# A change to a kernel

A Trainium2 kernel in raw Bass. Each change is traced through the code before it is run; then its result is given, and at the end why.

## The inputs

From the reference program:

~~~python
D_MODEL = 1024
BATCH = 1
SEQ = 256
DEPTH = 1
PLE_DIM = 256
EPS = 1e-6
ROPE_THETA = 10000.0
MOBA_HEADS = 8
MOBA_HEAD_DIM = 64
MOBA_BLOCK = 256
MOBA_TOPK = 3
MOBA_Q_CHUNK = 16
MOBA_WIDTH = MOBA_HEADS * MOBA_HEAD_DIM
MLA_HEADS = 8
MLA_Q_LORA = 256
MLA_KV_LORA = 128
MLA_NOPE_DIM = 64
MLA_ROPE_DIM = 32
MLA_V_DIM = 64
MLA_QK_DIM = MLA_NOPE_DIM + MLA_ROPE_DIM
MLA_WIDTH = MLA_HEADS * MLA_V_DIM
MLA_Q_BLOCK = 128
N_EXPERTS = 32
TOP_K = 4
D_EXPERT = 1024
SWIGLU_LIMIT = 7.0
SWIGLU_ALPHA = 1.702
EXPERT_ROW_BLOCK = 128
IN_SPLITS = (MOBA_WIDTH, MOBA_WIDTH, MOBA_WIDTH, MLA_Q_LORA, MLA_KV_LORA, MLA_ROPE_DIM, D_MODEL, D_MODEL)
D_IN = 3 * MOBA_WIDTH + MLA_Q_LORA + MLA_KV_LORA + MLA_ROPE_DIM + 2 * D_MODEL
CHUNK = 64
N_MEM = 256
MEM_HEADS = 4
MEM_HEAD_DIM = D_MODEL // MEM_HEADS
MIX_WIDTH = D_MODEL
HG_WIDTH = MIX_WIDTH // 2
HG_HEADS = 4
HG_HEAD_DIM = HG_WIDTH // HG_HEADS
SB_WIDTH = MIX_WIDTH - HG_WIDTH
SB_HEADS = 8
SB_BLOCK = 128
D_FF = 2816
def setup_inputs(seed=0):
    out = dict(first_inputs(seed))
    for name, value in second_inputs(seed + 1).items():
        if name != "x":
            out[name + "_2"] = value
    return out
def setup_inputs(seed=0):
    import zlib
    import numpy as np
    out = dict(_drawn_inputs(seed))
    spreads = {}
    factors = {'moba_q_norm': 3.197,
     'moba_k_norm': 4.007,
     'mla_q_lat_norm': 8.0,
     'mla_kv_lat_norm': 4.194,
     'mla_q_norm': 3.175,
     'mla_k_norm': 4.929,
     'b_gate_up': 8.0,
     'b_down': 8.0,
     'g_ple': 8.0,
     'ffn1_norm_2': 7.203,
     'mix_norm_2': 3.469,
     'hg_gnorm_2': 8.0,
     'sb_gnorm_2': 29.698,
     'mem_q_norm_2': 8.0,
     'mem_kv_norm_2': 8.0,
     'ffn2_norm_2': 22.838}
    for name, (base, spread) in spreads.items():
        noise = np.random.default_rng([zlib.crc32(name.encode()), seed]).standard_normal(out[name].shape)
        drawn = base * np.exp(spread * noise) if base else spread * noise
        out[name] = __import__('jax').numpy.asarray(drawn.astype(out[name].dtype))
    for name, factor in factors.items():
        out[name] = (out[name] * factor).astype(out[name].dtype)
    return out
~~~

## The kernel

This version passes the check below. Parts that the changes do not touch are left out, as marked.

~~~python
from contextlib import ExitStack
from typing import NamedTuple
import numpy as np
import concourse.bass as bass
from concourse import mybir
F32 = mybir.dt.float32
F32R = mybir.dt.float32r
BF16 = mybir.dt.bfloat16
I32 = mybir.dt.int32
ALU = mybir.AluOpType
ACT = mybir.ActivationFunctionType
AXX = mybir.AxisListType.X
S, D, EPS = 256, 1024, 1e-6
# ... lines 14 to 28 left out
    for half, cc, cs in ((32, C_RC, C_RS), (16, C_MC, C_MS)):
# ... lines 30 to 73 left out
class Plan:
    def __init__(self):
        self.parts, self.of = [], {}
        add = self.add
# ... lines 78 to 91 left out
        for e in range(NE + 1):
# ... lines 93 to 98 left out
            if e:
                add(("down", e - 1), [("w_down", 4 * k, 4, 0, 1024) for k in range(2)], e - 1, False)
# ... lines 101 to 110 left out
        for x, c0 in (("hv", 1024), ("hg", 1536)):
            add(x, [("w_in_2", 4 * i, 4, c0, 512) for i in range(2)])
# ... lines 113 to 118 left out
        self.ffn("ffn2")
        self.place()
    def add(self, key, parts, expert=-1, split=True):
        self.of[key] = [len(self.parts) + i for i in range(len(parts))]
        self.parts += [Part(name, expert, k0, k, c0, n, split) for name, k0, k, c0, n in parts]
    def ffn(self, f):
        for b in range(DFF // 256):
            for i, x in enumerate(("gate", "up")):
                self.add((f, x, b), [(f + "_w_gu_2", 0, 8, i * DFF + b * 256, 256)])
        for k in range(DFF // 256):
            self.add((f, "down", k), [(f + "_w_down_2", 2 * k, 2, 0, 1024)])
# ... lines 130 to 134 left out
    def place(self):
        first, crowded, behind = (self.of[k][0] for k in (("gate_up", 0), ("gate_up", CHECK), ("ple_gate", 0)))
        self.apart, self.aside = self.of["gate_up", 0][3], self.of["down", 0][0]
# ... lines 138 to 141 left out
        while i < len(self.parts):
# ... lines 143 to 156 left out
            for k, s in enumerate(slots):
# ... lines 158 to 167 left out
class Chunks:
    def __init__(self, chunks):
        self.chunks = chunks
    def __getitem__(self, at):
        p, k, cols = at
        return self.chunks[k][p, cols]
class Count:
    def __init__(self, name, sem, known):
        self.name, self.sem, self.known, self.new = name, sem, known, {}
        self.last = None
    def stage(self, name):
        self.at, self.n = self.sem(f"{self.name}_{name}_done"), 0
    def now(self, *keys):
        self.n += 1
        for k in keys:
            assert k not in self.new, k
            self.new[k] = (self.at, self.n)
        self.last = self.at, self.n
        return self.at, 1
# ... lines 187 to 197 left out
def build(nc, d, out, known):
    plan = Plan()
    parts, of = plan.parts, plan.of
    with ExitStack() as ctx:
# ... lines 202 to 207 left out
        def place(name, n, *types):
            o = at[0]
            at[0] += -(-4 * n // 64) * 64
            return [nc.alloc_sbuf_tensor_at(f"{name}{i}", [128, n * 2 if t == BF16 else n], t, offset=o)
                    for i, t in enumerate(types)]
# ... lines 213 to 215 left out
        (x_t,) = place("xres", 2 * D, F32)
# ... lines 217 to 228 left out
        PS = ctx.enter_context(nc.psum_tensor("PS", [128, 8, 512], F32))
# ... lines 230 to 237 left out
        def W(o, *shape):
            return view(Wt, o, shape)
# ... lines 240 to 255 left out
        def rows(w, k0, nk, c0, n):
            return w[k0 * 128:(k0 + nk) * 128, c0:c0 + n].rearrange("(k p) n -> p k n", p=128)
        stat_at = [0]
        def stats(n):
            o = stat_at[0]
            stat_at[0] += n
            assert stat_at[0] <= 640
            return stat[:, o:o + n]
# ... lines 264 to 271 left out
        def raw_chunk(i, kk):
            if i == plan.apart:
                return (W(6144, 2048), W(10240, 2048))[kk]
            return chunks(raw(i), i)[:, kk, :]
        def down_half(i, kk, dh):
            if i == plan.aside:
                return aside[kk][dh]
            return chunks(raw(i), i)[:, kk, dh * 512:(dh + 1) * 512]
        def hi(i):
            return held(ring_r, i, SLOT // 2)
        def lo(i):
            return held(ring_r, i, 0)
        aside = [[v[:, 0:512], v[:, 512:1024]] for v in (cst[:, C_HM:C_HM + 1024], W(12288, 1024), W(14336, 1024))]
        aside.append([more_t[:, 0:512], W(21632, 512)])
        def chunks(v, i):
            return v.rearrange("p (k n) -> p k n", k=parts[i].k)
        pe, act, dve, pool = (Count(n, sem, known.get(n)) for n in ("pe", "act", "dve", "pool"))
        def ready(i):
            if not parts[i].split:
                return in_memory(i)
            return (dve if plan.on_vector(i) else pool)["lo", i]
        (x_in0, x_in1, id_in, colv_in, rowv_in, tables_in, hm_in, bgu_in, bd_in, wr_in, p_in, mem_in, final_in, out_done) = (
# ... lines 294 to 299 left out
        tail = of["down", NE - 1][1]
# ... lines 301 to 307 left out
        xs = W(12096, 2, D)
        rx = stats(2)
# ... lines 310 to 332 left out
        ss_a, ss_l, ss_b = stats(32), stats(4), stats(32)
        ss_q, ss_k = ss_b[:, 0:16], ss_b[:, 16:32]
        mx_s, sm_s = {n: stats(16) for n in ("moba", "mla")}, {n: stats(16) for n in ("moba", "mla")}
        rq = stats(16)
        table_out, tables_out = stats(1), stats(12)
        SUMS = {n: stats(4) for n in ("out", "after", "ple", "mix", "mem", "ffn2", "final")}
        ss_of = {n: stats(2) for n in ("out", "after", "mem_s", "ple", "mix", "mem", "ffn2", "final")}
        hT32 = W(18240, 8, 256)
        hnl, hnh, rn = R32(0, 2, D), R32(2048, 2, D), ss_of["out"]
# ... lines 342 to 356 left out
        m8, nmx, sm_r = W(R0 + 400, 2, 8), stats(2), stats(2)
# ... lines 358 to 360 left out
        cs = stats(2)
# ... lines 362 to 375 left out
        normed = W(0, 2, D)
        KT, VM = 19968, 17920
        kT, vm = W(KT, 8, 256), W(VM, 2, 1024)
        mem, mem_sq = W(14336, D), W(KT, D)
# ... lines 380 to 384 left out
        hT = (R32(6144, 22, 256), R32(6144 + 5632, 22, 256))
# ... lines 386 to 407 left out
        lb, om, mxx, eb = stats(4), stats(4), stats(4), stats(4)
        ss_hg, ss_sb = stats(8), stats(16)
# ... lines 410 to 414 left out
        mixed = W(2048, 2, D)
        SBS = 64 ** -0.5
# ... lines 417 to 423 left out
        def pair(bp):
            return PS[:, bp:bp + 2, :].rearrange("p b (j t) -> p (b j) t", j=4)
        def hm(n):
            return bc(C(C_HM + n * 128, 128), [128, 8, 128], 1)
        def sb_bank(g):
            return 6 if g % 2 else 2
        def sb_views(g):
            return (W(768 * (g % 2), 2, 384), W(15360 + 768 * (g % 2), 2, 384),
                    PS[:, sb_bank(g):sb_bank(g) + 2, 0:384])
        m_qT, m_P, m_PT = W(10240, 8, 256), W(12288, 8, 256), W(14336, 2, 4, 256)
        oT = (R32(4096, 8, 256), R32(6144, 8, 256))
# ... lines 435 to 440 stand in the diff
        def moba_k(h, k0, k1):
            return qkTa[(h % 2) * 64:(h % 2) * 64 + 64, 4 + h // 2, k0:k1]
        def mla_q(h, q):
            return qkT[0:96, h, q * 128:(q + 1) * 128]
        def mla_k(h, k0, k1):
            return qkT[0:96, 8 + h, k0:k1]
        def tensor(e):
            def idle_products(bank, n):
                for _ in range(n):
                    e.matmul(PS[:, bank, :], notb[:, :], bc(notb[:, :], [128, 4, 128], 1), start=True, stop=True,
                             skip_group_check=True)
            def turn_pair(src, c0, m, bank, key):
                for c in range(m):
                    for h in range(2):
                        o = PS[:, bank, c * 256 + h * 128:c * 256 + h * 128 + 128]
                        t = e.transpose(o, src[:, h, (c0 + c) * 128:(c0 + c + 1) * 128], ident)
                t.then_inc(*pe.now(key))
            def tok(lT, of_w, h, o, key, chunk=None, nk=8):
                kper = nk // len(of_w)
                hs = slice(h * 128, (h + 1) * 128)
                for k in range(nk):
                    i, kk = of_w[k // kper], k % kper
                    if h == 0 and kk == 0:
                        e.wait_ge(*ready(i))
                    if chunk is not None and k % 2 == 0:
                        e.wait_ge(*dve[chunk, k // 2])
                    whi, wlo = chunks(hi(i), i), chunks(lo(i), i)
# ... lines 468 to 471 left out
            def tok_part(lT, of_w, part, h, o, key, waits=()):
                i, hs = of_w[part], slice(h * 128, (h + 1) * 128)
                nk = parts[i].k
                if h == 0 and i > 1:
                    e.wait_ge(*ready(i))
                whi, wlo = chunks(hi(i), i), chunks(lo(i), i)
                for kk in range(nk):
# ... lines 479 to 481 left out
                    if h == 0 and i in (0, 1):
                        e.wait_ge(*dve["lo", i, kk])
# ... lines 484 to 488 left out
            def feat(rT, i, bank, key, chunk=None):
                e.wait_ge(*ready(i))
                whi, wlo = chunks(hi(i), i), chunks(lo(i), i)
# ... lines 492 to 500 left out
            def feat_halves(rT, i, bank, key, chunk=None):
                e.wait_ge(*ready(i))
                whi, wlo = chunks(hi(i), i), chunks(lo(i), i)
# ... lines 504 to 521 left out
            def tok_both(lT, i, bank, key):
                e.wait_ge(*ready(i))
                whi, wlo = chunks(hi(i), i), chunks(lo(i), i)
# ... lines 525 to 532 left out
            def small(lT, nk, i, n0, n, h, o, key, last):
                e.wait_ge(*ready(i))
                w = chunks(raw(i), i)
# ... lines 536 to 539 left out
            def half_feat(rT, i, bank, kh, key, chunk=None):
                if kh == 0:
                    e.wait_ge(*ready(i))
                whi, wlo = chunks(hi(i), i), chunks(lo(i), i)
# ... lines 544 to 553 left out
            def into(name, base, key, rT, two, last, rsb):
# ... lines 555 to 572 left out
                for h in range(2):
                    t = e.matmul(PS[:, rsb, h * 128:(h + 1) * 128], ss_of[name][:, h:h + 1].to_broadcast([128, 128]), ident,
# ... lines 575 to 612 left out
            for h, x_in in enumerate((x_in0, x_in1)):
# ... lines 614 to 720 left out
            def logits(k):
                e.wait_ge(*(dve if k // 2 % 2 else act)["hT", k // 2, k % 2])
# ... lines 723 to 738 left out
            def biases(n):
                one_e = selb[0:96, n:n + 1].to_broadcast([96, 64])
                for bank, c0 in ((bank_g(n), 0), (bank_u(n), DE)):
                    for hf in range(2):
                        e.matmul(PS[hf * 64:hf * 64 + 64, bank, :], one_e, bgub[0:96, c0 + hf * 512:c0 + hf * 512 + 512],
                                 start=True, stop=False, skip_group_check=True)
            for i in range(4):
                e.wait_ge(*(dve if i % 2 else act)["hT", i, 1])
# ... lines 747 to 759 left out
            def gather(g, i, bank):
                for c in range(2):
                    for h in range(2):
                        if c == 0:
                            e.wait_ge(*dve["PG", g, h])
                        for z, half in enumerate((hnh, hnl)):
                            t = e.matmul(PS[:, bank, c * 256:(c + 1) * 256], half[:, h, 256 * i + c:256 * i + 256:2],
# ... lines 767 to 790 left out
            def gate_up(n):
# ... lines 792 to 800 left out
                for kp in range(4):
                    if n == 0 and kp < 3:
                        e.wait_ge(*dve["hnl", 1, min(kp + 1, 2)])
# ... lines 804 to 812 left out
                    e.wait_ge(*ready(w))
                    if i == 0:
                        e.wait_ge(*dve["XG", g, kp])
# ... lines 816 to 822 left out
                    t.then_inc(*pe.now(("w", w), *([("gu", n)] if kp == 3 else [])))
# ... lines 824 to 848 left out
            def down(n):
                for kp in range(2):
# ... lines 851 to 853 left out
                    if w != tail:
                        e.wait_ge(*ready(w))
                    for kk in range(4):
                        if w == tail:
                            e.wait_ge(*((tail_in[kk], 16) if kk < 3 else ready(w)))
                        for dh in range(2):
                            t = e.matmul(PS[dh * 64:dh * 64 + 64, BDN, :], HT[:, kk, kp * 64:kp * 64 + 64],
                                         down_half(w, kk, dh), start=kp == 0 and kk == 0,
                                         stop=kp == 1 and kk == 3, skip_group_check=True)
                    t.then_inc(*pe.now(("w", w), *([("dn", n)] if kp == 1 else [])))
            def combine(n):
                e.wait_ge(*dve["YR", n])
                for half in (YRh, YRl):
                    for h in range(2):
                        for dh in range(2):
                            p0 = dh * 64
                            t = e.matmul(PS[:, BY + 2 * h + dh, :], PW[n % 2][p0:p0 + 64, h * 128:(h + 1) * 128],
                                         half[p0:p0 + 64, :], start=False, stop=False, skip_group_check=True)
                t.then_inc(*pe.now(("comb", n)))
            def combine_last():
# ... lines 874 to 876 left out
                for dh in range(2):
                    for h in range(2):
                        p0 = dh * 64
                        for half in (YRh, YRl):
                            t = e.matmul(PS[:, BY + 2 * h + dh, :], PW[n % 2][p0:p0 + 64, h * 128:(h + 1) * 128],
                                         half[p0:p0 + 64, :], start=False, stop=half is YRl, skip_group_check=True)
# ... lines 883 to 906 left out
            def crowded():
# ... lines 908 to 912 left out
                with e.If(most > CAP):
                    for c in range(8):
                        for h in range(2):
                            o = PS[:, 4 + c // 2, (c % 2) * 256 + h * 128:(c % 2) * 256 + h * 128 + 128]
                            for half in (hnh, hnl):
                                m = e.matmul(o, half[:, h, c * 128:(c + 1) * 128].bitcast(F32), ident, start=half is hnh,
                                             stop=half is hnl, skip_group_check=True)
# ... lines 920 to 929 left out
            for n in range(NE):
# ... lines 931 to 943 left out
                if n:
# ... lines 945 to 948 left out
                    down(n - 1)
# ... lines 950 to 966 left out
            down(NE - 1)
# ... lines 968 to 986 left out
            def ffn(f, xT):
                for blk in range(1, 11):
                    for x in ("gate", "up"):
                        if blk == 1 and x == "up":
                            e.wait_ge(*dve[f + "N", 3])
                        if blk == 2 and x == "up":
                            e.wait_ge(*act[f, "silu", 0])
                            e.wait_ge(*dve[f, "hT", 0])
                        if blk > 2:
                            e.wait_ge(*(act[f, "silu", blk - 2] if x == "gate" else dve[f, "hT", blk - 2]))
                        feat_halves(xT, of[f, x, blk][0], ffn_bank(x, blk), (f, x, blk),
                                    f + "N" if blk == 1 and x == "gate" else None)
                e.wait_ge(*dve[f, "hT", 9])
                e.wait_ge(*act[f, "silu", 10])
                for kp in range(9):
                    w = of[f, "down", kp][0]
                    e.wait_ge(*ready(w))
                    e.wait_ge(*dve[f, "hT", kp])
                    for kk, h in ((0, 0), (0, 1), (1, 0), (1, 1)):
                        c, hs = 2 * kp + kk, slice(h * 128, (h + 1) * 128)
                        for q, (z, half) in enumerate(((0, hi(w)), (0, lo(w)), (1, hi(w)))):
                            for nb in range(2):
                                t = e.matmul(PS[:, 4 + 2 * h + nb, :], hT[z][:, c, hs],
                                             chunks(half, w)[:, kk, nb * 512:(nb + 1) * 512], start=c == 0 and q == 0,
                                             stop=False, skip_group_check=True)
                    t.then_inc(*pe.now(("w", w)))
            def ffn_last(f, h, nb, end=False):
                hs = slice(h * 128, (h + 1) * 128)
                for kp in (9, 10):
                    w = of[f, "down", kp][0]
                    if h + nb == 0:
                        e.wait_ge(*ready(w))
                        e.wait_ge(*dve[f, "hT", kp])
                    for kk in range(2):
                        for z, half in ((0, hi(w)), (0, lo(w)), (1, hi(w))):
                            t = e.matmul(PS[:, 4 + 2 * h + nb, :], hT[z][:, 2 * kp + kk, hs],
                                         chunks(half, w)[:, kk, nb * 512:(nb + 1) * 512], start=False,
                                         stop=kp == 10 and kk == 1 and z == 1, skip_group_check=True)
                    if end and kp == 9:
                        t.then_inc(*pe.now(("w", w)))
                t.then_inc(*pe.now((f, "down", h, nb), *([("w", w)] if end else [])))
            def ffn_two(f):
                return [(of[f, x, 0][0], i, (f, x, 0)) for i, x in enumerate(("gate", "up"))]
# ... lines 1030 to 1032 left out
            for nb, h in ((0, 0), (0, 1), (1, 0)):
                ffn_last("ffn1", h, nb)
            into("mix", 0, "mixT", mix_xT, [(of["qf", 2 + c][0], 4 + c, ("qf", 2 + c)) for c in range(2)],
                 lambda: ffn_last("ffn1", 1, 1, True), 7)
# ... lines 1037 to 1139 left out
            def out_product(kh, nb, h):
                w = of["out2", kh][nb]
                if h == 0:
                    e.wait_ge(*ready(w))
                hs, o = slice(h * 128, (h + 1) * 128), PS[:, 4 + 2 * nb + h, :]
                for kk in range(4):
# ... lines 1146 to 1148 left out
                    whi, wlo = chunks(hi(w), w), chunks(lo(w), w)
# ... lines 1150 to 1197 left out
            mem_values(0)
            mem_turn(2)
            mem_values(1)
            mem_turn(3)
            mem_values(2)
            mem_values(3)
            def mem_out(b, h):
                tok(oT, of["mem_o", b], h, PS[:, 2 * b + h, :], ("mem_o", b, h), "oT" if b + h == 0 else None)
            for b, h in ((0, 0), (0, 1), (1, 0)):
                mem_out(b, h)
            into("ffn2", 4, "ffn2T", xT, ffn_two("ffn2"), lambda: mem_out(1, 1), 2)
# ... lines 1209 to 1216 stand in the diff
                while made[0] <= i:
                    j = made[0]
                    made[0] += 1
                    if parts[j].split:
                        e.wait_ge(*in_memory(j))
                        e.copy(hi(j), raw(j)).then_inc(*act.now(("hi", j)))
            def turned(dst, i, bank, name, from_t, key):
                e.wait_ge(*pe[from_t])
                for c in range(2):
                    t = e.activation(dst[0][:, 2 * i + c, :], PS[:, bank, c * 256:(c + 1) * 256], ACT.Identity,
                                     scale=gain(name, 2 * i + c))
                    t.then_inc(*act.now((key, i, c)))
            def squares(name, h, nb, junk=None):
                e.wait_ge(*dve["x_" + name, h, nb])
                e.activation((normed if junk is None else junk)[:, h, nb * 512:(nb + 1) * 512], x[:, h, nb * 512:(nb + 1) * 512], ACT.Square,
                             accum_out=SUMS[name][:, 2 * h + nb:2 * h + nb + 1]).then_inc(*act.now(("sq_" + name, h, nb)))
            def root(name, h, ss):
                e.wait_ge(*dve["ms_" + name, h])
                e.activation(ss[:, h:h + 1], ss[:, h:h + 1], ACT.Sqrt).then_inc(*act.now(("root_" + name, h)))
            def exps(a, scale):
                e.wait_ge(*dve[a, "max1"])
                for o in range(8):
                    e.activation(P1[:, o, :], s1[:, o, :], ACT.Exp, bias=mx_s[a][:, o:o + 1], scale=scale if a == "moba" else rq[:, o:o + 1],
                                 accum_out=sm_s[a][:, o:o + 1]).then_inc(*act.now((a, "exp1", o)))
                e.wait_ge(*dve[a, "max0"])
                for o in range(8):
                    e.activation(P0[:, o, :], s0[:, o, :], ACT.Exp, bias=mx_s[a][:, 8 + o:9 + o], scale=scale if a == "moba" else rq[:, 8 + o:9 + o],
                                 accum_out=sm_s[a][:, 8 + o:9 + o]).then_inc(*act.now((a, "exp0", o)))
# ... lines 1245 to 1259 left out
            def squares_x(h, x_in):
                e.wait_ge(x_in, 16)
                e.activation(xs[:, h, :], x[:, h, :], ACT.Square,
                             accum_out=rx[:, h:h + 1]).then_inc(*act.now(("sq_xs", h)))
            def times_rx(o, ps, h, key):
                e.activation(o, ps, ACT.Identity, scale=rx[:, h:h + 1]).then_inc(*act.now(key))
# ... lines 1266 to 1270 left out
            def hi_chunks(i):
                for k in range(parts[i].k):
# ... lines 1273 to 1276 left out
                    e.copy(chunks(hi(i), i)[:, k, :], chunks(raw(i), i)[:, k, :]).then_inc(*act.now(("hi", i, k)))
# ... lines 1278 to 1284 left out
            e.activation(rx, rx, ACT.Sqrt).then_inc(*act.now("root_x"))
# ... lines 1286 to 1292 left out
            e.activation(W(SC, 32, 64), qk3, ACT.Square).then_inc(*act.now("sq_a"))
            hi_to(7)
            e.wait_ge(*dve["ms_a"])
            e.activation(ss_a, ss_a, ACT.Sqrt).then_inc(*act.now("root_a"))
# ... lines 1297 to 1302 left out
            for i, (c0, c1) in enumerate(((0, 256), (256, 384))):
                for h in range(2):
                    e.activation(lat[:, h, c0:c1], cc[:, h, c0:c1], ACT.Square,
                                 accum_out=ss_l[:, 2 * i + h:2 * i + h + 1]).then_inc(*act.now(("sq_l", i, h)))
            for i in range(2):
                e.wait_ge(*dve["ms_l", i])
                e.activation(ss_l[:, 2 * i:2 * i + 2], ss_l[:, 2 * i:2 * i + 2], ACT.Sqrt).then_inc(*act.now(("root_l", i)))
# ... lines 1310 to 1314 left out
            for h in range(2):
                e.wait_ge(*pe["gate", 0, h])
                e.activation(gates[:, h, 0:512], PS[:, 6 + h, :], ACT.Sigmoid,
                             scale=rx[:, h:h + 1]).then_inc(*act.now(("gate", 0, h)))
# ... lines 1319 to 1329 left out
            e.activation(W(SC, 16, 96), qb, ACT.Square).then_inc(*act.now("sq_qb"))
            hi_to(15)
            e.wait_ge(*dve["k_pe"])
            e.activation(W(SC + 1536, 16, 96), kb, ACT.Square).then_inc(*act.now("sq_kb"))
# ... lines 1334 to 1338 left out
            e.activation(ss_b, ss_b, ACT.Sqrt).then_inc(*act.now("root_b"))
            for h in range(2):
                e.wait_ge(*pe["gate", 2, h])
                e.activation(gates[:, h, 1024:1536], PS[:, 6 + h, :], ACT.Sigmoid,
                             scale=rx[:, h:h + 1]).then_inc(*act.now(("gate", 2, h)))
# ... lines 1344 to 1374 left out
            e.activation(table_out, ident[:, 0:1], ACT.Sqrt).then_inc(*act.now("table0"))
# ... lines 1376 to 1378 left out
            for h in range(2):
                squares("out", h, 0)
            e.wait_ge(*dve["bias_2", "rest"])
            e.copy(bgub[64:96, :], bgu[64:96, :]).then_inc(*act.now(("bias_2", 64)))
            def x_chunks(i):
                e.wait_ge(*pe["x_t", i])
                for c in range(2):
                    e.activation(hT32[:, 2 * i + c, :], PS[:, 4 + i, c * 256:c * 256 + 256], ACT.Identity,
                                 scale=gain("g_ffn", 2 * i + c)).then_inc(*act.now(("hT", i, c)))
            squares("out", 0, 1)
            x_chunks(0)
            squares("out", 1, 1)
            act.stage("experts")
            e.wait_ge(*dve["ms_out"])
            e.activation(rn, rn, ACT.Sqrt).then_inc(*act.now("root_out"))
            x_chunks(2)
            e.wait_ge(*dve["factor_out"])
            for h in range(2):
                e.activation(hnh[:, h, :], x[:, h, :], ACT.Identity, scale=rn[:, h:h + 1]).then_inc(*act.now(("hnh", h)))
# ... lines 1398 to 1408 left out
            def spilled(n):
                e.wait_ge(o_go["act"], 1)
                e.sem_clear(o_go["act"])
                for j in range(8):
                    e.wait_ge(o_v, 2 + 5 * j + 1)
                    e.activation(osg, ogm, ACT.Sigmoid, scale=1.702).then_inc(o_a, 1)
# ... lines 1415 to 1422 left out
            def memory_norm(h):
                e.wait_ge(mem_in, 16 * (h + 1))
                e.wait_ge(*dve["crowded"])
                e.activation(mem_sq, mem, ACT.Square, accum_out=ss_of["mem_s"][:, h:h + 1]).then_inc(*act.now(("sq_mem_s", h)))
                root("mem_s", h, ss_of["mem_s"])
            def beside(n):
                if n in MEM_T:
                    j = MEM_T.index(n)
                    e.wait_ge(*pe["beside", n])
                    for c in range(4):
                        k = 4 * (j % 2) + c
                        t = e.activation(mT[0][:, k, (j // 2) * 128:(j // 2) * 128 + 128], PS[:, BM, c * 128:(c + 1) * 128],
                                         ACT.Identity, scale=gain("mem_kv_norm_2", k))
# ... lines 1436 to 1450 left out
            for n in range(NE):
# ... lines 1452 to 1457 left out
                e.activation(sg, gm, ACT.Sigmoid, scale=1.702).then_inc(*act.now(("sg", n)))
# ... lines 1459 to 1480 left out
            rp = ss_of["after"]
            for nb in range(2):
                for h in range(2):
                    squares("after", h, nb, W(2048, 2, D))
            e.wait_ge(*dve["ms_after"])
            e.activation(rp, rp, ACT.Sqrt).then_inc(*act.now("root_after"))
            hi_to(of["ple_gate", 1][1])
            e.wait_ge(*dve["factor_after"])
            def ple_gate(b, h):
                e.wait_ge(*pe["ple", b, h])
                e.activation(PS[:, 2 * b + h, :], PS[:, 2 * b + h, :], ACT.Sigmoid,
                             scale=rp[:, h:h + 1]).then_inc(*act.now(("ple", b, h)))
            def factor_root(name):
                e.wait_ge(*dve["ms_" + name])
                e.activation(ss_of[name], ss_of[name], ACT.Sqrt).then_inc(*act.now("root_" + name))
# ... lines 1496 to 1507 left out
            for h in range(2):
                squares("ple", h, 0)
# ... lines 1510 to 1513 left out
            squares("ple", 0, 1)
            ple_gate(1, 1)
            e.activation(table_out, ident[:, 0:1], ACT.Sqrt).then_inc(*act.now("table2"))
            squares("ple", 1, 1)
# ... lines 1518 to 1523 left out
            def ffn(f):
                for blk in range(11):
# ... lines 1526 to 1540 left out
                    e.copy(hT[0][:, 2 * blk:2 * blk + 2, :],
                           two(PS[:, 1, :]) if blk == 0 else ffn_halves("up", blk)[0]).then_inc(*act.now((f, "hT", blk)))
                if f == "ffn1":
# ... lines 1544 to 1546 left out
                    e.activation(notb[:, :], nge, ACT.Identity, scale=1e30).then_inc(*act.now("notb"))
                e.activation(table_out, ident[:, 0:1], ACT.Sqrt).then_inc(*act.now(f + "_table"))
                for kp in range(11):
                    hi_to(min(of[f, "down", kp][0] + 3, len(parts) - 1))
            act.stage("ffn1")
            ffn("ffn1")
            for h in range(2):
                squares("mix", h, 0)
            for i in range(2):
                turned(mix_xT, i, i, "mix_norm_2", ("mixT", i), "mixT")
            for h in range(2):
                squares("mix", h, 1)
# ... lines 1559 to 1572 left out
            def sq_copy(c, bank):
                e.wait_ge(*pe["sqk", c])
                e.activation(sq_[:, 2 * c:2 * c + 2, :], PS[:, bank, :].rearrange("p (c t) -> p c t", c=2), ACT.Identity,
                             scale=SBS).then_inc(*act.now(("sqk", c)))
# ... lines 1577 to 1585 left out
            def sb_exp(g):
# ... lines 1587 to 1592 left out
                e.activation(l, l, ACT.Exp, scale=-1.0).then_inc(*act.now(("sb_exp", g)))
# ... lines 1594 to 1664 left out
            e.activation(W(EEO, 16, 64), so16, ACT.Square).then_inc(*act.now("sq_sb"))
            table(ACT.Sqrt, "table_sqrt")
            hi_to(of["out2", 0][0])
            e.wait_ge(*dve["ms_sb"])
            e.activation(ss_sb, ss_sb, ACT.Sqrt).then_inc(*act.now("root_sb"))
            table(ACT.Silu, "table_silu2")
            tok_copy("hg", 1)
            table(ACT.Sqrt, "table_sqrt2")
# ... lines 1673 to 1675 left out
            e.activation(W(EO, 8, 128), PS[:, 0:2, :].rearrange("p h (g d) -> p (h g) d", g=4),
                         ACT.Square).then_inc(*act.now("sq_hg"))
            e.wait_ge(*dve["ms_hg"])
            e.activation(ss_hg, ss_hg, ACT.Sqrt).then_inc(*act.now("root_hg"))
# ... lines 1680 to 1683 left out
            for h in range(2):
                squares("mem", h, 0)
            for i in range(2):
                turned(oT, i, i, "mem_q_norm_2", ("mem_qT", i), "mem_qT")
            for h in range(2):
                squares("mem", h, 1)
# ... lines 1690 to 1695 left out
            def mem_exps(hd):
                e.wait_ge(*dve["mem_max", hd])
                for h in range(2):
                    e.activation(m_P[:, 2 * hd + h, :], m_s[:, 2 * hd + h, :], ACT.Exp, bias=m_mx[hd][:, h:h + 1], scale=m_scale,
                                 accum_out=m_sm[hd][:, h:h + 1]).then_inc(*act.now(("mem_exp", hd, h)))
# ... lines 1701 to 1720 left out
            table(ACT.Sqrt, "table4")
            hi_to(of["mem_o", 1][1] + 1)
            for h in range(2):
                squares("ffn2", h, 0)
            for i in range(2):
                turned(xT, i, 4 + i, "ffn2_norm_2", ("ffn2T", i), "ffn2T")
            hi_to(of["mem_o", 1][1] + 2)
            for h in range(2):
                squares("ffn2", h, 1)
            factor_root("ffn2")
            for i in (2, 3):
                turned(xT, i, 4 + i, "ffn2_norm_2", ("ffn2T", i), "ffn2T")
            hi_to(of["mem_o", 1][1] + 4)
            factor_row("ffn2", 2)
            renormed("ffn2", 4, xT2)
# ... lines 1736 to 1744 stand in the diff
                while made[0] <= i:
                    j = made[0]
                    made[0] += 1
                    if parts[j].split and plan.on_vector(j):
                        e.wait_ge(*act["hi", j])
                        e.tensor_tensor(lo(j), raw(j), hi(j).bitcast(F32), ALU.subtract).then_inc(*dve.now(("lo", j)))
            def turned(dst, i, bank, name, key):
                e.wait_ge(*act[key, i, 1])
                for c in range(2):
                    t = e.scalar_tensor_tensor(out=dst[1][:, 2 * i + c, :], in0=PS[:, bank, c * 256:(c + 1) * 256],
# ... lines 1755 to 1761 left out
            def mean_square(ss, n, key):
                e.tensor_scalar(ss, ss, 1.0 / n, EPS, ALU.mult, ALU.add).then_inc(*dve.now(key))
            def inverse(ss, root):
                e.wait_ge(*act[root])
                e.reciprocal(ss, ss).then_inc(*dve.now(("inv", root)))
                e.wait_ge(*dve.last)
            def normalize(name, h, ss, src, dst, key, sums=None):
                if sums is None:
                    e.wait_ge(*act["sq_" + name, h])
                else:
                    e.wait_ge(*act["sq_" + sums, h, 1])
                    e.tensor_tensor(ss[:, h:h + 1], SUMS[sums][:, 2 * h:2 * h + 1], SUMS[sums][:, 2 * h + 1:2 * h + 2],
                                    ALU.add).then_inc(*dve.now(("sum_" + name, h)))
                    e.wait_ge(*dve.last)
                mean_square(ss[:, h:h + 1], D, ("ms_" + name, h))
                inverse(ss[:, h:h + 1], ("root_" + name, h))
                e.tensor_scalar(dst[:, h, :], src[:, h, :], ss[:, h:h + 1], None, ALU.mult).then_inc(*dve.now((key, h)))
            def head_squares(ss, v, g, dd, o, key):
# ... lines 1780 to 1782 left out
                e.tensor_reduce(ss, sq, AXX, ALU.add).then_inc(*dve.now((key, "sum")))
# ... lines 1784 to 1793 left out
            def masked_max(a, scale):
# ... lines 1795 to 1797 left out
                for n, part, of_part, c0 in (("1", s1[:, :, 128:256], s1, 0), ("0", s0, s0, 8)):
                    e.tensor_tensor(part, part, cm, ALU.add).then_inc(*dve.now((a, "mask" + n)))
                    e.wait_ge(*dve.last)
                    e.tensor_reduce(mx[:, c0:c0 + 8], of_part, AXX, ALU.max).then_inc(*dve.now((a, "top" + n)))
                    e.wait_ge(*dve.last)
                    m = mx[:, c0:c0 + 8]
                    if a == "moba":
                        t = e.tensor_scalar(m, m, -scale, None, ALU.mult)
                    else:
                        t = e.scalar_tensor_tensor(out=m, in0=m, scalar=-1.0, in1=rq[:, c0:c0 + 8], op0=ALU.mult, op1=ALU.mult)
                    t.then_inc(*dve.now((a, "max" + n)))
            def token_factor(rn, sums, key):
                e.tensor_tensor(rn, sums[:, 0:4:2], sums[:, 1:4:2], ALU.add).then_inc(*dve.now("sum_" + key))
                e.wait_ge(*dve.last)
                mean_square(rn, D, "ms_" + key)
                e.wait_ge(*act["root_" + key])
                e.reciprocal(rn, rn).then_inc(*dve.now("factor_" + key))
            def probs(a, n):
                c0, p = (0, P1) if n else (8, P0)
                sm = sm_s[a][:, c0:c0 + 8]
                e.wait_ge(*act[a, f"exp{n}", 7])
                e.reciprocal(sm, sm).then_inc(*dve.now((a, "inv", n)))
# ... lines 1820 to 1832 left out
            def lo_chunks(i):
                for k in range(parts[i].k):
                    e.wait_ge(*act["hi", i, k])
                    e.tensor_tensor(chunks(lo(i), i)[:, k, :], chunks(raw(i), i)[:, k, :], chunks(hi(i), i)[:, k, :].bitcast(F32),
                                    ALU.subtract).then_inc(*dve.now(("lo", i, k)))
# ... lines 1838 to 1843 left out
            mean_square(rx, D, "ms_x")
            e.wait_ge(*act["root_x"])
            e.reciprocal(rx, rx).then_inc(*dve.now("rx"))
# ... lines 1847 to 1850 left out
            mean_square(ss_a, 64, "ms_a")
            lo_to(7)
            inverse(ss_a, "root_a")
# ... lines 1854 to 1861 left out
            for i, (n, last) in enumerate(((256, 1), (128, 1))):
                e.wait_ge(*act["sq_l", i, 1])
                mean_square(ss_l[:, 2 * i:2 * i + 2], n, ("ms_l", i))
            lo_to(8)
            for i in range(2):
                inverse(ss_l[:, 2 * i:2 * i + 2], ("root_l", i))
            for h in range(2):
                for i, (c0, c1) in enumerate(((0, 256), (256, 384))):
                    t = e.tensor_scalar(lat[:, h, c0:c1], cc[:, h, c0:c1], ss_l[:, 2 * i + h:2 * i + h + 1], None, ALU.mult)
# ... lines 1871 to 1908 left out
            mean_square(ss_b, 96, "ms_b")
# ... lines 1910 to 1915 left out
            inverse(ss_b, "root_b")
# ... lines 1917 to 1968 left out
            def residual(name, h, nb, bank, key, scale=None):
                e.wait_ge(*pe[key])
                o = x[:, h, nb * 512:(nb + 1) * 512]
                if scale is None:
                    t = e.tensor_tensor(o, PS[:, bank, :], o, ALU.add)
                else:
                    t = e.scalar_tensor_tensor(out=o, in0=PS[:, bank, :], scalar=scale, in1=o, op0=ALU.mult, op1=ALU.add)
# ... lines 1976 to 1984 left out
            def x_chunks(i):
                e.wait_ge(*pe["x_t", i])
                for c in range(2):
                    e.tensor_scalar(hT32[:, 2 * i + c, :], PS[:, 4 + i, c * 256:c * 256 + 256], gain("g_ffn", 2 * i + c), None,
                                    ALU.mult).then_inc(*dve.now(("hT", i, c)))
# ... lines 1990 to 1995 left out
            token_factor(rn, SUMS["out"], "out")
            x_chunks(3)
            def normed_rest(h, part):
                c0, c1 = ((0, 256), (256, 512), (512, D))[part]
                e.wait_ge(*act["hnh", h])
                e.scalar_tensor_tensor(out=hnl[:, h, c0:c1], in0=x[:, h, c0:c1], scalar=rn[:, h:h + 1],
                                       in1=hnh[:, h, c0:c1].bitcast(F32), op0=ALU.mult,
# ... lines 2003 to 2079 left out
            def memory_norm(h):
                ss = ss_of["mem_s"][:, h:h + 1]
                e.wait_ge(*act["sq_mem_s", h])
                mean_square(ss, D, ("ms_mem_s", h))
                inverse(ss, ("root_mem_s", h))
                e.tensor_scalar(mem, mem, ss, None, ALU.mult).then_inc(*dve.now(("mem_n", h)))
# ... lines 2086 to 2111 left out
            e.reciprocal(sm_r, sm_r).then_inc(*dve.now("coef_i"))
# ... lines 2113 to 2116 left out
            for z, v in enumerate((coef, c_rest, c_rest)):
# ... lines 2118 to 2167 left out
            token_factor(ss_of["after"], SUMS["after"], "after")
# ... lines 2169 to 2175 left out
            def factor(name):
                e.wait_ge(*act["sq_" + name, 1, 1])
                token_factor(ss_of[name], SUMS[name], name)
# ... lines 2179 to 2209 left out
            def lower_bound():
# ... lines 2211 to 2217 left out
                e.reciprocal(eb, eb).then_inc(*dve.now("lb_inv"))
# ... lines 2219 to 2222 left out
            def ffn(f):
                for blk in range(11):
# ... lines 2225 to 2243 left out
                    e.wait_ge(*act[f, "hT", blk])
                    e.wait_ge(*dve.last)
                    hv, lv = (z[:, 2 * blk:2 * blk + 2, :] for z in hT)
                    e.tensor_tensor(lv, u, hv.bitcast(F32), ALU.subtract).then_inc(*dve.now((f, "hT", blk)))
                if f == "ffn1":
                    lower_bound()
                for kp in range(9):
                    lo_to(min(of[f, "down", kp][0] + 3, len(parts) - 1))
                lo_to(min(of[f, "down", 10][0] + 2, len(parts) - 1))
            def ffn_out(f, after, h, nb):
                residual(after, h, nb, 4 + 2 * h + nb, (f, "down", h, nb), 0.5)
            dve.stage("ffn1")
            ffn("ffn1")
            for nb, h in ((0, 0), (0, 1), (1, 0)):
                ffn_out("ffn1", "mix", h, nb)
            for i in range(2):
                turned(mix_xT, i, i, "mix_norm_2", "mixT")
            ffn_out("ffn1", "mix", 1, 1)
# ... lines 2262 to 2369 left out
            def out_norm(what, v, ss, s2, dst, dd, key):
                e.wait_ge(*act["sq_" + what])
                e.tensor_reduce(ss, s2, AXX, ALU.add).then_inc(*dve.now("sum_" + what))
                e.wait_ge(*dve.last)
                mean_square(ss, dd, "ms_" + what)
                inverse(ss, "root_" + what)
                e.tensor_tensor(dst, v, bc(ss, [128, 1024 // dd, dd], 2), ALU.mult).then_inc(*dve.now(key))
# ... lines 2377 to 2408 left out
            def mem_probs(hd):
                P = m_P[:, 2 * hd:2 * hd + 2, :]
                e.wait_ge(*act["mem_exp", hd, 1])
                e.reciprocal(m_sm[hd], m_sm[hd]).then_inc(*dve.now(("mem_inv", hd)))
# ... lines 2413 to 2437 left out
            for h in range(2):
                residual("ffn2", h, 0, h, ("mem_o", 0, h))
            lo_to(of["mem_o", 1][1] + 1)
            residual("ffn2", 0, 1, 2, ("mem_o", 1, 0))
            for i in range(2):
                turned(xT, i, 4 + i, "ffn2_norm_2", "ffn2T")
            residual("ffn2", 1, 1, 3, ("mem_o", 1, 1))
            lo_to(of["mem_o", 1][1] + 2)
            factor("ffn2")
            for i in (2, 3):
                turned(xT, i, 4 + i, "ffn2_norm_2", "ffn2T")
            lo_to(of["mem_o", 1][1] + 3)
            renormed("ffn2", 4, "ffn2_norm_2", xT2, "ffn2N")
            dve.stage("ffn2")
# ... lines 2452 to 2468 stand in the diff
                while made[0] <= i:
                    j = made[0]
                    made[0] += 1
                    if parts[j].split and not plan.on_vector(j):
                        e.wait_ge(*act["hi", j])
                        e.tensor_tensor(lo(j), raw(j), hi(j).bitcast(F32), ALU.subtract).then_inc(*pool.now(("lo", j)))
            pool.stage("split")
            e.wait_ge(*act["qk", 0])
            e.dma_start(rowv[:, :], d["rowv"].to_broadcast([128, ROW_N])).then_inc(rowv_in, 16)
            e.dma_start(cst[:, 128:C_HM], d["cst"][:, 128:C_HM]).then_inc(tables_in, 16)
            e.wait_ge(tables_in, 16)
# ... lines 2480 to 2510 left out
            e.dma_start(final_g, d["final_norm_2"].to_broadcast([128, D])).then_inc(final_in, 16)
        def sync(e):
# ... lines 2513 to 2515 left out
            def load_before(i):
                while made[0] < len(plan.loads) and plan.loads[made[0]][0] < i:
# ... lines 2518 to 2522 left out
                    if p.name in PACKED:
                        src = w[p.c0 // p.n].rearrange("p (k n) -> p k n", k=p.k)
                    elif p.expert < 0:
                        src = rows(w, p.k0, p.k, p.c0, p.n)
# ... lines 2527 to 2530 left out
                    if j == 0:
                        e.dma_start(chunks(raw(0), 0)[:, 0:2, :], src[:, 0:2, :]).then_inc(first_in, 16)
                        e.dma_start(chunks(raw(0), 0)[:, 2:4, :], src[:, 2:4, :]).then_inc(loaded[0], 16)
# ... lines 2534 to 2537 left out
                    elif j == plan.aside:
                        e.wait_ge(*pe["logits"])
                        e.wait_ge(*act["bias_2", 64])
                        for k, v in enumerate((cst[:, C_HM:C_HM + 1024], W(12288, 1024), W(14336, 1024))):
# ... lines 2542 to 2544 left out
                    elif j == tail:
                        for k in range(3):
                            e.dma_start(chunks(raw(j), j)[:, k, :], src[:, k, :]).then_inc(tail_in[k], 16)
                        e.dma_start(chunks(raw(j), j)[:, 3, :], src[:, 3, :]).then_inc(in_memory(j)[0], 16)
# ... lines 2549 to 2552 left out
                    else:
# ... lines 2554 to 2556 left out
                        e.dma_start(chunks(raw(j), j), src).then_inc(in_memory(j)[0], 16)
# ... lines 2558 to 2571 left out
                    e.wait_ge(o_pe, 8 + j if j < 2 else 9 + j - 1)
                    src = d["w_down"][bass.ds(n, 1), j * 256:(j + 1) * 256, :]
                    e.dma_start(ob2[j % 2], src.rearrange("a (k p) m -> p (a k) m", p=128)).then_inc(o_dma[j % 2], 16)
                e.wait_ge(o_v, 2 + 8 * 5 + 4)
            e.wait_ge(*dve["counts"])
            most = e.value_load(cnt[0:1, 32:33], min_val=0, max_val=S)
            with e.If(most > CAP):
                e.wait_ge(*pe["comb", CHECK - 2])
                with e.Fori(0, NE) as n:
                    m = e.value_load(cnt[0:1, bass.ds(n, 1)], min_val=0, max_val=S)
                    with e.If(m > CAP):
# ... lines 2583 to 2591 stand in the diff
            block.vector(vector)
            block.scalar(scalar)
            block.gpsimd(gpsimd)
        return {c.name: c.table() for c in (pe, act, dve, pool)}
def kernel(**inputs):
    import concourse.bacc as bacc
    from concourse.bass_utils import run_bass_kernel_spmd
    a = {k: np.asarray(v) for k, v in inputs.items()}
    arrays = {}
    for n in BIG:
        v = a[n]
# ... lines 2603 to 2612 left out
    arrays["final_norm_2"] = np.ascontiguousarray(a["final_norm_2"].reshape(1, D))
    arrays["colv"] = np.ascontiguousarray(np.concatenate([a[n].reshape(-1, 128).T for n, _ in COLV], axis=1))
    arrays["rowv"] = np.ascontiguousarray(np.concatenate([a[n].reshape(1, -1) for n, _ in ROWV], axis=1))
    known = {}
    for _ in range(2):
# ... lines 2618 to 2620 left out
        out = nc.dram_tensor("out_0", (S, D), F32, kind="ExternalOutput").ap()
        known = build(nc, d, out, known)
    r = run_bass_kernel_spmd(nc, [{f"in_{n}": v for n, v in arrays.items()}], core_ids=[0])
    return r.results[0]["out_0"].reshape(1, S, D)
~~~

## The check

Each version is built for the chip and then run in the instruction-level simulator with its race detector on. The run must end, and the outputs must be finite and agree with the reference within bounds. A version can fail by a data race, a semaphore race, a deadlock, NaN or inf, wrong values, a read of memory that it has not written, or a refusal by the build. The simulator fills memory that was never written with NaN and refuses most reads of bytes that still belong to an earlier tile.

## Change 1, to the kernel above

~~~diff
--- before.py
+++ after.py
@@ -435,6 +435,10 @@
         m_s = PS[:, 0:4, :].rearrange("p b (j k) -> p (b j) k", j=2)
         m_scale = 256 ** -0.5
         final_g = W(KT, 1024)
+        end_junk = W(2048, 2, D)
+        end_pieces = (((0, 512), (512, 512)), ((0, 512), (512, 256), (768, 256)))
+        end_sums = [[stats(1) for _ in pieces] for pieces in end_pieces]
+        end_shares = [[stats(1) for _ in pieces] for pieces in end_pieces]
         m_mx, m_sm = [stats(2) for _ in range(4)], [stats(2) for _ in range(4)]
         def moba_q(h, q):
             return qkTa[(h % 2) * 64:(h % 2) * 64 + 64, h // 2, q * 128:(q + 1) * 128]
@@ -1209,8 +1213,19 @@
             pe.stage("ffn2")
             ffn("ffn2", xT2)
             for h in range(2):
-                for nb in range(2):
-                    ffn_last("ffn2", h, nb)
+                for n, (c0, cols) in enumerate(end_pieces[h]):
+                    o = PS[:, 4 + 2 * h + c0 // 512, c0 % 512:c0 % 512 + cols]
+                    for kp in (9, 10):
+                        w = of["ffn2", "down", kp][0]
+                        if h + n == 0:
+                            e.wait_ge(*ready(w))
+                            e.wait_ge(*dve["ffn2", "hT", kp])
+                        for kk in range(2):
+                            for z, half in ((0, hi(w)), (0, lo(w)), (1, hi(w))):
+                                t = e.matmul(o, hT[z][:, 2 * kp + kk, h * 128:(h + 1) * 128],
+                                             chunks(half, w)[:, kk, c0:c0 + cols], start=False,
+                                             stop=kp == 10 and kk == 1 and z == 1, skip_group_check=True)
+                    t.then_inc(*pe.now(("end", h, n)))
         def scalar(e):
             made = [0]
             def hi_to(i):
@@ -1736,9 +1751,16 @@
             act.stage("ffn2")
             ffn("ffn2")
             for h in range(2):
-                for nb in range(2):
-                    squares("final", h, nb)
-                root("final", h, ss_of["final"])
+                for n, (c0, cols) in enumerate(end_pieces[h]):
+                    e.wait_ge(*dve["x_end", h, n])
+                    e.activation(end_junk[:, h, c0:c0 + cols], x[:, h, c0:c0 + cols], ACT.Square,
+                                 accum_out=end_sums[h][n]).then_inc(*act.now(("sq_end", h, n)))
+                e.wait_ge(*dve["end_share", h, len(end_pieces[h]) - 1])
+                ss = ss_of["final"][:, h:h + 1]
+                e.activation(ss, end_shares[h][-1], ACT.Sqrt).then_inc(*act.now(("root_end", h)))
+                e.wait_ge(*dve["end_factor", h])
+                e.activation(normed[:, h, 0:512], normed[:, h, 0:512], ACT.Identity,
+                             scale=ss).then_inc(*act.now(("result", h)))
         def vector(e):
             made = [0]
             def lo_to(i):
@@ -2452,17 +2474,29 @@
             ffn("ffn2")
             e.wait_ge(final_in, 16)
             for h in range(2):
-                for nb in range(2):
-                    ffn_out("ffn2", "final", h, nb)
                 ss = ss_of["final"][:, h:h + 1]
-                e.wait_ge(*act["sq_final", h, 1])
-                e.tensor_tensor(ss, SUMS["final"][:, 2 * h:2 * h + 1], SUMS["final"][:, 2 * h + 1:2 * h + 2],
-                                ALU.add).then_inc(*dve.now(("sum_final", h)))
+                for n, (c0, cols) in enumerate(end_pieces[h]):
+                    o = x[:, h, c0:c0 + cols]
+                    e.wait_ge(*pe["end", h, n])
+                    e.scalar_tensor_tensor(out=o, in0=PS[:, 4 + 2 * h + c0 // 512, c0 % 512:c0 % 512 + cols], scalar=0.5,
+                                           in1=o, op0=ALU.mult, op1=ALU.add).then_inc(*dve.now(("x_end", h, n)))
+                    if n == 0:
+                        e.wait_ge(*dve.last)
+                        e.tensor_tensor(normed[:, h, 0:512], x[:, h, 0:512], final_g[:, 0:512],
+                                        ALU.mult).then_inc(*dve.now(("end_first", h)))
+                        e.wait_ge(*act["sq_end", h, 0])
+                        e.tensor_scalar(end_shares[h][0], end_sums[h][0], 1.0 / D, EPS, ALU.mult,
+                                        ALU.add).then_inc(*dve.now(("end_share", h, 0)))
+                for n in range(1, len(end_pieces[h])):
+                    e.wait_ge(*act["sq_end", h, n])
+                    e.wait_ge(*dve["end_share", h, n - 1])
+                    e.scalar_tensor_tensor(out=end_shares[h][n], in0=end_sums[h][n], scalar=1.0 / D, in1=end_shares[h][n - 1],
+                                           op0=ALU.mult, op1=ALU.add).then_inc(*dve.now(("end_share", h, n)))
+                e.wait_ge(*act["root_end", h])
+                e.reciprocal(ss, ss).then_inc(*dve.now(("end_factor", h)))
                 e.wait_ge(*dve.last)
-                mean_square(ss, D, ("ms_final", h))
-                inverse(ss, ("root_final", h))
-                e.scalar_tensor_tensor(out=normed[:, h, :], in0=x[:, h, :], scalar=ss, in1=final_g, op0=ALU.mult,
-                                       op1=ALU.mult).then_inc(*dve.now(("result", h)))
+                e.scalar_tensor_tensor(out=normed[:, h, 512:1024], in0=x[:, h, 512:1024], scalar=ss, in1=final_g[:, 512:1024],
+                                       op0=ALU.mult, op1=ALU.mult).then_inc(*dve.now(("result", h)))
         def gpsimd(e):
             made = [0]
             def lo_to(i):
@@ -2583,9 +2617,11 @@
                         spilled(n)
             load_before(len(parts))
             for h in range(2):
+                e.wait_ge(*act["result", h])
+                e.dma_start(out[h * 128:(h + 1) * 128, 0:512], normed[:, h, 0:512]).then_inc(out_done, 16)
                 e.wait_ge(*dve["result", h])
-                e.dma_start(out[h * 128:(h + 1) * 128, :], normed[:, h, :]).then_inc(out_done, 16)
-            e.wait_ge(out_done, 32)
+                e.dma_start(out[h * 128:(h + 1) * 128, 512:1024], normed[:, h, 512:1024]).then_inc(out_done, 16)
+            e.wait_ge(out_done, 64)
         with nc.Block() as block:
             block.sync(sync)
             block.tensor(tensor)
~~~

### Trace

1. The hunks, in the diff's order.
 - Setup: `end_junk = W(2048, 2, D)`; `end_pieces`; ten new `stats(1)` columns.
 - Tensor: the four `ffn_last("ffn2", h, nb)` calls become five pieces in PSUM banks 4 to 7, keyed `("end", h, n)`.
 - Scalar: squares into `end_junk`, sums into `end_sums`, a root into `ss_of["final"]`, then an in-place scale of `normed[:, h, 0:512]`.
 - Vector: a residual per piece, `end_first`, `end_share`, a reciprocal, and the second half of the result.
 - Sync: two stores per h, and a wait on `out_done` for 64.

2. Setup. Do the columns exceed `stat_at[0] <= 640`? The printed `stats` calls add up to 269 columns before the change (207 through `ss_of`, then 62). Ten more give 279. Some lines are left out; the growth is small. The pieces are 512+512 for h=0 and 512+256+256 for h=1, covering 1024 columns each time.

3. `end_junk` covers words 2048 to 4095. Could an earlier reader still hold them? `normed` is words 0 to 2047, and `hT` starts at word 6144, so neither overlaps. `final_g` is at 19968. The ACT write follows `e.wait_ge(*dve["x_end", h, n])`, which follows `pe["end", h, n]`. The Trainium skill on TensorE states that matmuls start and complete in program order, so every earlier PE read of this area is finished. ACT and DVE readers of earlier contents precede these points in their own queues, with the ffn2 chain between. The first write is therefore after the visible uses.

4. Tensor pieces, addresses. `o = PS[:, 4 + 2*h + c0 // 512, c0 % 512:c0 % 512 + cols]`:
 - (0,0): bank 4, columns 0:512.
 - (0,1): bank 5, columns 0:512.
 - (1,0): bank 6, columns 0:512.
 - (1,1): bank 7, columns 0:256.
 - (1,2): 768//512 = 1, bank 7, columns 256:512.

 The earlier loop over kp 0 to 8 writes `PS[:, 4 + 2 * h + nb, :]` with `start` at c=0, so all the bits are set. The pieces use `start=False` and accumulate over c = 18 to 21. The weight slice `chunks(half, w)[:, kk, c0:c0 + cols]` matches. The waits at `h + n == 0` cover kp 9 and 10 once, and serve the later pieces in queue order. The numbers are right.

5. The removed signals. `("ffn2", "down", h, nb)` was awaited by `ffn_out("ffn2", ...)`, which is also removed. The old calls had `end=False` and so gave no `("w", w)` signal. No visible waiter is left orphaned.

6. Tensor against Vector on PSUM. After piece (1,1) the PE does `t.then_inc(*pe.now(("end", 1, 1)))` and issues piece (1,2) with no wait. DVE does `e.wait_ge(*pe["end", 1, 1])` and then reads `PS[:, 7, 0:256]`. Is anything between this read and the 12 matmuls that write `PS[:, 7, 256:512]`? In the tensor hunk the only waits stand under `if h + n == 0`. On the DVE side the wait for `("end", 1, 2)` comes after the read of (1,1). Nothing orders the pair. The bytes are disjoint, but the bank is the same and both use all four quadrants.

7. The Trainium skill on PSUM states that two engines on the same bank and quadrant at once raise `PSUM_COLLISION`, disjoint columns included, and that semaphores must guard by bank. The other pieces have a bank each: while DVE reads bank 4 the PE writes 5, and while it reads 6 the PE writes 7. Only (1,1) and (1,2) share one.

8. Can the two overlap in time? If the matmuls stream one column per cycle, piece (1,0) takes about 12 × 215 ns = 2.6 µs and each piece of 256 about 1.3 µs. With end(0,1) as zero, (1,1) ends near 3.9 µs and (1,2) near 5.2 µs. DVE after end(0,1) runs the residual (about 0.66 µs), waits for the square (0.8), the share, root and reciprocal (about 0.7), and a 512-column product (0.65), near 2.9 µs. Then `x_end(1,0)`, `end_first`, and the share after `sq_end(1,0)` bring it near 4.6 µs. The read of bank 7 then falls inside the write of (1,2). The margin is some tenths of a microsecond; a slower PE widens the overlap, a slower DVE or ACT chain closes it. By ordering alone the conflict stands.

9. Deadlock. For h=0, DVE does x_end 0, end_first, then waits `sq_end 0`. ACT needs only `x_end 0`. DVE does share 0 and x_end 1; ACT does `sq_end 1`; DVE does share 1; ACT waits `end_share 0,1` and takes the root; DVE waits `root_end` and does the reciprocal; ACT waits `end_factor` and scales. For h=1 the middle trip is n=1 and `len(end_pieces[1]) - 1` is 2. DVE issues residuals (1,1) and (1,2) before waiting for sq (1,1). No cycle appears.

10. Same-engine hazards on DVE. `end_first` reads x after `e.wait_ge(*dve.last)`. `end_share[h][n]` waits `dve["end_share", h, n - 1]`. The reciprocal's output is awaited through `dve.last` before its use as a scalar. The last product reads x columns whose residuals have lower counts than that wait. ACT's scale reads `normed` written by `end_first`, which precedes `end_factor`; `ss`, first written by ACT, is rewritten by DVE only after `root_end`.

11. Values. Share 0 is sum/D + EPS and later shares add sum/D, so the root is of mean square plus EPS. The first half is x·g·ss and the second x·ss·g; both equal the old result. `normed` as squares junk from ffn2 was written by ACT before `sq_ffn2`, which `factor("ffn2")` awaits.

12. Stores. The first half waits `act["result", h]` and the second `dve["result", h]`. Four DMAs add 16 each, giving 64, which is the final wait. A single full-count wait cannot be met early.

13. Weighing. Arithmetic, stats, waits and stores hold. The one fault is bank 7: DVE's read of (1,1) is unordered with PE's write of (1,2). The bytes do not overlap, so what remains is whether a bank conflict is observed; by the estimate it can be. The forecast is a PSUM bank conflict.

Verdict before the run: it fails with a data race (chance of passing: 35 in 100).

### Result

The version failed with a data race.

~~~text
PsumBankConflict: PSUM bank conflict (core 0): DVE READ(PS) and the earlier PE WRITE(PS) both use PSUM bank 7, partitions 0-31, and nothing orders them: the earlier instruction is PE instruction #7090 and engine DVE is only synchronized with PE instructions through #7078.
Prior Instruction I-9277 :  PE Matmult out=[dt.float32@PS_set+3840:[[4096, 128], [1, 256]]] in=[dt.float32r@ring1_50_set+7936:[[24576, 128], [1, 256]], dt.float32r@work1_52_set+17280:[[22400, 128], [1, 128]]] start_tensor_calc=False stop_tensor_calc=True tile_size=(128, 128) tile_position=(0, 0)  update:S[pe_ffn2_done]++1
Current Instruction I-11122 : DVE TensorScalarPtr wait:S[pe_ffn2_done]>=33 out=[dt.float32@xres0_54_set+1536:[[2048, 128], [1, 256]]] in=[dt.float32@PS_set+3584:[[4096, 128], [1, 256]], 0.5, dt.float32@xres0_54_set+1536:[[2048, 128], [1, 256]]] op0=AluOpType.mult reverse0=False op1=AluOpType.add reverse1=False apply_transpose=False is_tensor_scalar_addr=False is_scalar_tensor_tensor=True is_tensor_tensor_scan=False negate_second_output=False  update:S[dve_ffn2_done]++1
~~~

## Trying a fix

Step 6 found it. Prior I-9277, PE #7090, writes PS+3840, piece (1,2). DVE I-11122 reads PS+3584, piece (1,1), after count 33, ordered only through #7078. Its residual must await ("end", 1, 2); a DVE wait keeps the pieces and accumulation banks.

~~~diff
--- before.py
+++ after.py
@@ -2478,5 +2478,5 @@
                 for n, (c0, cols) in enumerate(end_pieces[h]):
                     o = x[:, h, c0:c0 + cols]
-                    e.wait_ge(*pe["end", h, n])
+                    e.wait_ge(*pe["end", h, n if n == 0 else len(end_pieces[h]) - 1])
                     e.scalar_tensor_tensor(out=o, in0=PS[:, 4 + 2 * h + c0 // 512, c0 % 512:c0 % 512 + cols], scalar=0.5,
                                            in1=o, op0=ALU.mult, op1=ALU.add).then_inc(*dve.now(("x_end", h, n)))
~~~

The first bank 7 read now waits for ("end", 1, 2), hence every matmul into that bank; bank 4, 5 and 6 waits keep their targets. The PE pieces wait for no end-stage DVE result, so no cycle forms. Counts, columns and stores are unchanged. The remaining risk is a second race hidden behind this message, perhaps over end_junk, whose earlier users are partly left out; the printed chain makes that unlikely. Chance of passing: 91 in 100.

The patched version passed the check.

The run confirms that the wait closes the bank 7 conflict and that nothing hidden behind it, `end_junk` included, fails the check; the patched version was not run on a chip. The patch cures the fault and keeps all five pieces, giving up the overlap of residual (1,1) with the matmuls of (1,2). "Its residual must await ("end", 1, 2)" is too strong: PE could instead wait for `x_end` (1,1) before piece (1,2).

## Why change 1 failed

The rule that decides the case is in the message and in the Trainium skill on PSUM: two engines on one bank and quadrant must be ordered, whatever the columns. Before the change each of banks 4 to 7 had one `ffn_last` key, given by its last matmul, so a residual that waited for its key had the whole bank to itself.

A run on a chip can go wrong: accesses that overlap in time raise `PSUM_COLLISION`, and colliding reads mostly return wrong data. Whether the two would overlap in time there was not tested.

The trace in hindsight. Steps 6 and 7 decided it: the missing wait between pieces (1,1) and (1,2), and the rule that guards by bank, not by bytes. Step 8's timings are estimates, and the message shows only missing order, not overlap. Step 11's "both equal the old result" holds in exact arithmetic only: the sums are grouped differently and the first half multiplies by the gain before the factor, so fp32 rounding can differ. Steps 2 and 3 rested partly on left-out lines: the full stat total and other users of words 2048 to 4095. The failing version was built and ran as far as the conflict, so its stat total fitted. The patched version keeps `end_junk` and the third piece of h=1, and its pass settles, for the check, the words and what steps 9 to 12 say of waits, values and stores.

To carry over. When a PSUM output is split into smaller pieces so that a reader can start early, check that no two pieces share a bank and quadrant unless the reader waits for the last writer there, or the later writer waits for the reader.
